# Opening phase of the first block: seven key/value units share the grouped pass with uneven piece sizes, and the input scaling and hi/lo split move off GpSimd

A Trainium2 kernel in raw Bass, reviewed for correctness before it was run.

## The reference

~~~python
import jax, jax.numpy as jnp
from jax import lax
import numpy as np
D_MODEL = 2048
BATCH = 1
SEQ = 256
DEPTH = 1
CTX_LEN = 256
GRID_W = 64
HEAD_DIM = 128
ATT_W = (3 * D_MODEL) // 4
N_Q_HEADS = ATT_W // HEAD_DIM
N_KV_HEADS = 4
Q_PER_KV = N_Q_HEADS // N_KV_HEADS
KV_W = N_KV_HEADS * HEAD_DIM
FNET_W = D_MODEL // 4
N_FNET_GROUPS = 4
FNET_GROUP = FNET_W // N_FNET_GROUPS
ROPE_THETA = 10000.0
ROPE_AXIS_DIM = HEAD_DIM // 2
ROPE_NFREQ = ROPE_AXIS_DIM // 2
Q_BLOCK = 128
EPS = 1e-6
OFF_Q = 0
OFF_K = OFF_Q + ATT_W
OFF_V = OFF_K + KV_W
OFF_ZA = OFF_V + KV_W
OFF_UB = OFF_ZA + ATT_W
OFF_ZB = OFF_UB + FNET_W
OFF_GA = OFF_ZB + FNET_W
OFF_GB = OFF_GA + D_MODEL
IN_W = OFF_GB + D_MODEL
R_ZA = 0
R_UB = OFF_UB - OFF_ZA
R_ZB = OFF_ZB - OFF_ZA
R_GA = OFF_GA - OFF_ZA
R_GB = OFF_GB - OFF_ZA
def _rmsnorm(x, g):
    xf = x.astype(jnp.float32)
    y = xf * lax.rsqrt(jnp.mean(xf * xf, axis=-1, keepdims=True) + EPS)
    return (y * g.astype(jnp.float32)).astype(x.dtype)
def _modulate(h, shift, scale):
    return h * (1 + scale) + shift
def _heads(p, lo, n_heads):
    b, n, _ = p.shape
    return p[..., lo:lo + n_heads * HEAD_DIM].reshape(b, n, n_heads, HEAD_DIM)
def _axial_rope_tables(n_tokens):
    rows = n_tokens // GRID_W
    row_pos = jnp.repeat(jnp.arange(rows, dtype=jnp.float32), GRID_W)
    col_pos = jnp.tile(jnp.arange(GRID_W, dtype=jnp.float32), rows)
    inv = ROPE_THETA ** (-jnp.arange(ROPE_NFREQ, dtype=jnp.float32) / ROPE_NFREQ)
    ang = jnp.stack([row_pos[:, None] * inv, col_pos[:, None] * inv], axis=1)
    return jnp.cos(ang), jnp.sin(ang)
def _rope(x, cos, sin):
    b, n, h, _ = x.shape
    xf = x.astype(jnp.float32).reshape(b, n, h, 2, 2, ROPE_NFREQ)
    x1, x2 = xf[..., 0, :], xf[..., 1, :]
    cc, ss = cos[None, :, None], sin[None, :, None]
    out = jnp.stack([x1 * cc - x2 * ss, x2 * cc + x1 * ss], axis=-2)
    return out.reshape(b, n, h, HEAD_DIM).astype(x.dtype)
def _attention(q, k, v):
    b, n = q.shape[:2]
    nblk = n // Q_BLOCK
    qb = q.reshape(b, nblk, Q_BLOCK, N_KV_HEADS, Q_PER_KV, HEAD_DIM).transpose(1, 0, 2, 3, 4, 5)
    def block(qi):
        s = jnp.einsum('bqhgd,bkhd->bhgqk', qi, k, preferred_element_type=jnp.float32)
        w = jax.nn.softmax(s, axis=-1).astype(v.dtype)
        return jnp.einsum('bhgqk,bkhd->bqhgd', w, v)
    o = lax.map(block, qb)
    return o.transpose(1, 0, 2, 3, 4, 5).reshape(b, n, ATT_W)
def _fourier_mix(u):
    b, n, _ = u.shape
    ug = u.astype(jnp.float32).reshape(b, n, N_FNET_GROUPS, FNET_GROUP)
    y = jnp.fft.fftn(ug, axes=(1, 3), norm="ortho").real
    return y.reshape(b, n, FNET_W).astype(u.dtype)
def _merge(p_rest, attn, w_pa, w_pb, w_o):
    z_a = p_rest[..., R_ZA:R_UB]
    u_b = p_rest[..., R_UB:R_ZB]
    z_b = p_rest[..., R_ZB:R_GA]
    g_a = jax.nn.sigmoid(p_rest[..., R_GA:R_GB])
    g_b = jax.nn.sigmoid(p_rest[..., R_GB:])
    y_a = (attn * jax.nn.silu(z_a)) @ w_pa
    y_b = (_fourier_mix(u_b) * jax.nn.silu(z_b)) @ w_pb
    return (g_a * y_a + g_b * y_b) @ w_o
def first_inputs(seed: int = 0) -> dict:
    key = jax.random.key(seed)
    ks = jax.random.split(key, 16)
    f32 = jnp.float32
    nrm = lambda k, shape, s: jax.random.normal(k, shape, f32) * s
    return {
        "x": nrm(ks[0], (BATCH, SEQ, D_MODEL), 1.0),
        "c": nrm(ks[1], (BATCH, D_MODEL), 1.0),
        "ctx": nrm(ks[2], (BATCH, CTX_LEN, D_MODEL), 1.0),
        "c_ctx": nrm(ks[3], (D_MODEL,), 1.0),
        "w_ada": nrm(ks[4], (DEPTH, D_MODEL, 3 * D_MODEL), D_MODEL ** -0.5),
        "b_ada": nrm(ks[5], (DEPTH, 3 * D_MODEL), 0.01),
        "norm_g": 1.0 + nrm(ks[6], (DEPTH, D_MODEL), 0.01),
        "w_in": nrm(ks[7], (DEPTH, D_MODEL, IN_W), D_MODEL ** -0.5),
        "q_norm_g": 1.0 + nrm(ks[8], (DEPTH, HEAD_DIM), 0.01),
        "k_norm_g": 1.0 + nrm(ks[9], (DEPTH, HEAD_DIM), 0.01),
        "w_proj_a": nrm(ks[10], (DEPTH, ATT_W, D_MODEL), ATT_W ** -0.5),
        "w_proj_b": nrm(ks[11], (DEPTH, FNET_W, D_MODEL), FNET_W ** -0.5),
        "w_out": nrm(ks[12], (DEPTH, D_MODEL, D_MODEL), D_MODEL ** -0.5),
        "final_g": 1.0 + nrm(ks[13], (D_MODEL,), 0.01),
    }
def first_block(x, c, ctx, c_ctx, w_ada, b_ada, norm_g, w_in, q_norm_g, k_norm_g,
              w_proj_a, w_proj_b, w_out, final_g):
    n_lat = x.shape[1]
    cos, sin = _axial_rope_tables(n_lat)
    q_scale = HEAD_DIM ** -0.5
    silu_c = jax.nn.silu(c)
    silu_cc = jax.nn.silu(c_ctx)
    xs, cs = x, ctx
    for l in range(DEPTH):
        last = l == DEPTH - 1
        w_l = w_in[l]
        shift, scale, gate = jnp.split(silu_c @ w_ada[l] + b_ada[l], 3, axis=-1)
        shift_c, scale_c, gate_c = jnp.split(silu_cc @ w_ada[l] + b_ada[l], 3, axis=-1)
        h = _modulate(_rmsnorm(xs, norm_g[l]), shift[:, None], scale[:, None])
        hc = _modulate(_rmsnorm(cs, norm_g[l]), shift_c, scale_c)
        pc_kv = hc @ w_l[:, OFF_K:OFF_ZA]
        kc = _rmsnorm(_heads(pc_kv, 0, N_KV_HEADS), k_norm_g[l])
        vc = _heads(pc_kv, KV_W, N_KV_HEADS)
        p = h @ w_l
        q = _rope(_rmsnorm(_heads(p, OFF_Q, N_Q_HEADS), q_norm_g[l]), cos, sin) * q_scale
        k = _rope(_rmsnorm(_heads(p, OFF_K, N_KV_HEADS), k_norm_g[l]), cos, sin)
        v = _heads(p, OFF_V, N_KV_HEADS)
        attn = _attention(q, jnp.concatenate([k, kc], axis=1), jnp.concatenate([v, vc], axis=1))
        y = _merge(p[..., OFF_ZA:], attn, w_proj_a[l], w_proj_b[l], w_out[l])
        new_xs = xs + gate[:, None] * y
        if not last:
            qc = _rmsnorm(_heads(hc @ w_l[:, OFF_Q:OFF_K], 0, N_Q_HEADS), q_norm_g[l]) * q_scale
            attn_c = _attention(qc, kc, vc)
            yc = _merge(hc @ w_l[:, OFF_ZA:], attn_c, w_proj_a[l], w_proj_b[l], w_out[l])
            cs = cs + gate_c * yc
        xs = new_xs
    return _rmsnorm(xs, final_g)
SB_HEADS = 16
SB_HEAD_DIM = 128
SB_BLOCK = 128
GDN_HEADS = 16
GDN_K_DIM = 128
GDN_V_DIM = 128
GDN_CONV = 4
GDN_CHUNK = 64
D_FF = -(-8 * D_MODEL // (3 * 256)) * 256
D_SB = SB_HEADS * SB_HEAD_DIM
D_GDN_K = GDN_HEADS * GDN_K_DIM
D_GDN_V = GDN_HEADS * GDN_V_DIM
D_GDN_QKV = 2 * D_GDN_K + D_GDN_V
IN_SPLITS = (D_SB, D_SB, D_SB, D_GDN_QKV, D_GDN_V, GDN_HEADS, GDN_HEADS, D_MODEL, D_MODEL)
IN_OFFSETS = tuple(int(o) for o in np.cumsum(IN_SPLITS)[:-1])
D_IN = int(sum(IN_SPLITS))
def _rms(x, w):
    xf = x.astype(jnp.float32)
    return xf * lax.rsqrt(jnp.mean(xf * xf, axis=-1, keepdims=True) + EPS) * w.astype(jnp.float32)
def _l2norm(x):
    return x * lax.rsqrt(jnp.sum(x * x, axis=-1, keepdims=True) + EPS)
def _heads_2(t, n, d):
    b, s, _ = t.shape
    return t.reshape(b, s, n, d).transpose(0, 2, 1, 3)
def _merge_heads(t):
    b, n, s, d = t.shape
    return t.transpose(0, 2, 1, 3).reshape(b, s, n * d)
def _causal_depthwise_conv(x, w):
    return lax.conv_general_dilated(
        x, w[:, None, :].astype(x.dtype), window_strides=(1,), padding=[(GDN_CONV - 1, 0)],
        dimension_numbers=('NWC', 'WIO', 'NWC'), feature_group_count=x.shape[-1])
def _stick_breaking(q, k, v):
    s_len, d = q.shape[2], q.shape[3]
    scale = d ** -0.5
    outs = []
    for i in range(s_len // SB_BLOCK):
        q0 = i * SB_BLOCK
        kend = q0 + SB_BLOCK
        z = jnp.einsum('bhqd,bhkd->bhqk', q[:, :, q0:kend], k[:, :, :kend]) * scale
        causal = jnp.arange(kend)[None, :] < (q0 + jnp.arange(SB_BLOCK))[:, None]
        log_1m = jnp.where(causal, jax.nn.log_sigmoid(-z), 0.0)
        after = lax.cumsum(log_1m, axis=3, reverse=True) - log_1m
        w = jnp.where(causal, jnp.exp(jax.nn.log_sigmoid(z) + after), 0.0)
        outs.append(jnp.einsum('bhqk,bhkd->bhqd', w, v[:, :, :kend]))
    return jnp.concatenate(outs, axis=2)
def _gated_delta_rule(q, k, v, g, beta):
    b, h, s_len, dk = q.shape
    dv = v.shape[-1]
    n, c = s_len // GDN_CHUNK, GDN_CHUNK
    q = q.reshape(b, h, n, c, dk)
    k = k.reshape(b, h, n, c, dk)
    v = v.reshape(b, h, n, c, dv)
    g = g.reshape(b, h, n, c)
    beta = beta.reshape(b, h, n, c)
    gc = jnp.cumsum(g, axis=-1)
    tril = jnp.tril(jnp.ones((c, c), dtype=bool))
    stril = jnp.tril(jnp.ones((c, c), dtype=bool), k=-1)
    diff = gc[..., :, None] - gc[..., None, :]
    decay = jnp.where(tril, jnp.exp(jnp.where(tril, diff, 0.0)), 0.0)
    kk = jnp.einsum('bhnrd,bhnid->bhnri', k, k)
    m = jnp.eye(c, dtype=q.dtype) + jnp.where(stril, beta[..., :, None] * kk * decay, 0.0)
    solve = lambda rhs: lax.linalg.triangular_solve(m, rhs, left_side=True, lower=True, unit_diagonal=True)
    w_v = solve(beta[..., None] * v)
    w_k = solve((beta * jnp.exp(gc))[..., None] * k)
    attn = jnp.einsum('bhnrd,bhnid->bhnri', q, k) * decay
    q_g = q * jnp.exp(gc)[..., None]
    k_dec = k * jnp.exp(gc[..., -1:] - gc)[..., None]
    g_last = jnp.exp(gc[..., -1])
    def step(state, xs):
        w_v_c, w_k_c, q_g_c, attn_c, k_dec_c, g_last_c = xs
        u = w_v_c - jnp.einsum('bhcd,bhde->bhce', w_k_c, state)
        o = jnp.einsum('bhcd,bhde->bhce', q_g_c, state) + jnp.einsum('bhcj,bhje->bhce', attn_c, u)
        state = g_last_c[..., None, None] * state + jnp.einsum('bhcd,bhce->bhde', k_dec_c, u)
        return state, o
    mv = lambda t: jnp.moveaxis(t, 2, 0)
    state0 = jnp.zeros((b, h, dk, dv), dtype=q.dtype)
    _, o = lax.scan(step, state0, (mv(w_v), mv(w_k), mv(q_g), mv(attn), mv(k_dec), mv(g_last)))
    return jnp.moveaxis(o, 0, 2).reshape(b, h, s_len, dv)
def second_inputs(seed: int = 0) -> dict:
    key = jax.random.key(seed)
    ks = jax.random.split(key, 20)
    f32 = jnp.float32
    nrm = lambda k, shape, s: jax.random.normal(k, shape, f32) * s
    gain = lambda k, shape: 1.0 + 0.02 * jax.random.normal(k, shape, f32)
    dt = jnp.exp(jax.random.uniform(ks[10], (DEPTH, GDN_HEADS), f32, np.log(1e-3), np.log(1e-1)))
    return {
        'x': nrm(ks[0], (BATCH, SEQ, D_MODEL), 1.0),
        'c': nrm(ks[1], (BATCH, D_MODEL), 1.0),
        'w_mod': nrm(ks[2], (DEPTH, D_MODEL, 6 * D_MODEL), 0.5 * D_MODEL ** -0.5),
        'b_mod': nrm(ks[3], (DEPTH, 6 * D_MODEL), 0.02),
        'norm1_w': gain(ks[4], (DEPTH, D_MODEL)),
        'w_in': nrm(ks[5], (DEPTH, D_MODEL, D_IN), D_MODEL ** -0.5),
        'q_norm_w': gain(ks[6], (DEPTH, SB_HEAD_DIM)),
        'k_norm_w': gain(ks[7], (DEPTH, SB_HEAD_DIM)),
        'conv_w': nrm(ks[8], (DEPTH, GDN_CONV, D_GDN_QKV), GDN_CONV ** -0.5),
        'a_log': jnp.log(jax.random.uniform(ks[9], (DEPTH, GDN_HEADS), f32, 1.0, 16.0)),
        'dt_bias': dt + jnp.log(-jnp.expm1(-dt)),
        'o_norm_w': gain(ks[11], (DEPTH, GDN_V_DIM)),
        'p_a': nrm(ks[12], (DEPTH, D_SB, D_MODEL), D_SB ** -0.5),
        'p_b': nrm(ks[13], (DEPTH, D_GDN_V, D_MODEL), D_GDN_V ** -0.5),
        'w_out': nrm(ks[14], (DEPTH, D_MODEL, D_MODEL), D_MODEL ** -0.5),
        'norm2_w': gain(ks[15], (DEPTH, D_MODEL)),
        'w_gate': nrm(ks[16], (DEPTH, D_MODEL, D_FF), D_MODEL ** -0.5),
        'w_up': nrm(ks[17], (DEPTH, D_MODEL, D_FF), D_MODEL ** -0.5),
        'w_down': nrm(ks[18], (DEPTH, D_FF, D_MODEL), D_FF ** -0.5),
    }
def second_block(x, c, w_mod, b_mod, norm1_w, w_in, q_norm_w, k_norm_w, conv_w, a_log, dt_bias,
              o_norm_w, p_a, p_b, w_out, norm2_w, w_gate, w_up, w_down):
    f32 = jnp.float32
    bsz, s_len, _ = x.shape
    h = x.astype(f32)
    c_act = jax.nn.silu(c.astype(f32))
    for l in range(DEPTH):
        mod = c_act @ w_mod[l].astype(f32) + b_mod[l].astype(f32)
        shift1, scale1, gate1, shift2, scale2, gate2 = [t[:, None, :] for t in jnp.split(mod, 6, axis=-1)]
        u = _rms(h, norm1_w[l]) * (1.0 + scale1) + shift1
        proj = u @ w_in[l].astype(f32)
        qa, ka, va, qkv_b, z_b, b_b, a_b, gate_a, gate_b = jnp.split(proj, IN_OFFSETS, axis=-1)
        qa = _rms(_heads_2(qa, SB_HEADS, SB_HEAD_DIM), q_norm_w[l])
        ka = _rms(_heads_2(ka, SB_HEADS, SB_HEAD_DIM), k_norm_w[l])
        va = _heads_2(va, SB_HEADS, SB_HEAD_DIM)
        o_a = _merge_heads(_stick_breaking(qa, ka, va))
        qkv_b = jax.nn.silu(_causal_depthwise_conv(qkv_b, conv_w[l]))
        qb, kb, vb = jnp.split(qkv_b, (D_GDN_K, 2 * D_GDN_K), axis=-1)
        qb = _l2norm(_heads_2(qb, GDN_HEADS, GDN_K_DIM)) * (GDN_K_DIM ** -0.5)
        kb = _l2norm(_heads_2(kb, GDN_HEADS, GDN_K_DIM))
        vb = _heads_2(vb, GDN_HEADS, GDN_V_DIM)
        beta = jax.nn.sigmoid(b_b).transpose(0, 2, 1)
        g = (-jnp.exp(a_log[l].astype(f32)) * jax.nn.softplus(a_b + dt_bias[l].astype(f32))).transpose(0, 2, 1)
        o_b = _gated_delta_rule(qb, kb, vb, g, beta)
        o_b = _rms(o_b, o_norm_w[l]) * jax.nn.silu(_heads_2(z_b, GDN_HEADS, GDN_V_DIM))
        o_b = _merge_heads(o_b)
        merged = (jax.nn.sigmoid(gate_a) * (o_a @ p_a[l].astype(f32))
                  + jax.nn.sigmoid(gate_b) * (o_b @ p_b[l].astype(f32)))
        h = h + gate1 * (merged @ w_out[l].astype(f32))
        u = _rms(h, norm2_w[l]) * (1.0 + scale2) + shift2
        ff = jax.nn.silu(u @ w_gate[l].astype(f32)) * (u @ w_up[l].astype(f32))
        h = h + gate2 * (ff @ w_down[l].astype(f32))
    return h.astype(x.dtype)
def setup_inputs(seed=0):
    out = dict(first_inputs(seed))
    for name, value in second_inputs(seed + 1).items():
        if name != "x":
            out[name + "_2"] = value
    return out
def reference(
    x, c, ctx, c_ctx, w_ada, b_ada, norm_g, w_in, q_norm_g, k_norm_g, w_proj_a, w_proj_b, w_out,
    final_g, c_2, w_mod_2, b_mod_2, norm1_w_2, w_in_2, q_norm_w_2, k_norm_w_2, conv_w_2,
    a_log_2, dt_bias_2, o_norm_w_2, p_a_2, p_b_2, w_out_2, norm2_w_2, w_gate_2, w_up_2,
    w_down_2,
):
    x = first_block(
        x, c, ctx, c_ctx, w_ada, b_ada, norm_g, w_in, q_norm_g, k_norm_g, w_proj_a, w_proj_b,
        w_out, final_g,
    )
    return second_block(
        x, c_2, w_mod_2, b_mod_2, norm1_w_2, w_in_2, q_norm_w_2, k_norm_w_2, conv_w_2, a_log_2,
        dt_bias_2, o_norm_w_2, p_a_2, p_b_2, w_out_2, norm2_w_2, w_gate_2, w_up_2, w_down_2,
    )
_drawn_inputs = setup_inputs
def setup_inputs(seed=0):
    import zlib
    import numpy as np
    out = dict(_drawn_inputs(seed))
    spreads = {}
    factors = {'ctx': 3.473,
     'b_ada': 8.0,
     'norm_g': 8.0,
     'q_norm_g': 8.0,
     'k_norm_g': 8.0,
     'final_g': 5.395,
     'b_mod_2': 2.756,
     'norm1_w_2': 8.0,
     'q_norm_w_2': 26.307,
     'k_norm_w_2': 28.749,
     'o_norm_w_2': 8.0,
     'norm2_w_2': 8.0}
    for name, (base, spread) in spreads.items():
        noise = np.random.default_rng([zlib.crc32(name.encode()), seed]).standard_normal(out[name].shape)
        drawn = base * np.exp(spread * noise) if base else spread * noise
        out[name] = __import__('jax').numpy.asarray(drawn.astype(out[name].dtype))
    for name, factor in factors.items():
        out[name] = (out[name] * factor).astype(out[name].dtype)
    return out
~~~

## The kernel before

This version passed the check below.

Parts that the change does not touch are left out, as marked.

~~~python
from collections import deque
from contextlib import ExitStack
import numpy as np
import concourse.bass as bass
from concourse import mybir
ACT = mybir.ActivationFunctionType
ALU = mybir.AluOpType
AX = mybir.AxisListType
F32 = mybir.dt.float32
F32R = mybir.dt.float32r
BF16 = mybir.dt.bfloat16
I32 = mybir.dt.int32
EPS = 1e-6
QS = 128 ** -0.5
NR, NH, NL = 7, 5, 4
HEADS = 5
S_PLACE = (1, 7), (1, 7), (2, 7), (2, 15), (3, 7), (3, 11), (3, 15), (4, 11), (4, 15), (4, 15)
V_LATE, Z_LATE = 1, 1
R_Q, R_GATE, R_OUT, R_MIX, R_PROJ, R_FF = 1.08, 1.08, 1.0, 0.3, 1.0, 1.0
CALLS = 4
MARGIN = 1.2
AHEAD = 3
LOADS = 8
C_C, C_CC, C_C2, C_BADA, C_NG, C_FG, C_BMOD, C_N1, C_N2 = 0, 16, 32, 48, 96, 112, 128, 224, 240
C_QG, C_KG, C_QN, C_KN, C_ON, C_SEL, C_EPS, C_E2, C_CONV = 256, 257, 258, 259, 260, 261, 263, 264, 272
N_COLS = C_CONV + 192
M_SX, M_AX, M_SC, M_AC, M_GATE, M_MOD, M_A1, M_A2, M_ON, M_FG = 0, 1, 2, 3, 4, 5, 11, 12, 13, 14
K_ID, K_ONE, K_CT, K_ST, K_DFT, K_CS = 0, 128, 256, 512, 768, 1792
N_K1 = 2048
K_TRI, K_TRII, K_MASK, K_M1, K_MNEG, K_SBM = 256, 384, 512, 1280, 1536, 1792
N_K2 = 1920
class Count:
    def __init__(self, handle):
        self.handle, self.value = handle, 0
    def add(self, n, when):
        self.value += n
        return [(self, self.value, when)]
def expected(tokens):
    return max((t[2] for t in tokens), default=0.0)
class Queue:
    def __init__(self, done, tail):
        self.ops, self.done, self.seen, self.time, self.tail = [], done, {}, 0.0, tail
    def wait(self, tokens):
        self.time = max(self.time, expected(tokens))
        for count, value, _ in tokens:
            if self.seen.get(count, 0) < value:
                self.seen[count] = value
                self.ops.append((count, value))
    def put(self, fn, needs, tell=True, cost=0.1):
        self.wait(needs)
        self.time += cost
        if not tell:
            self.ops.append(fn)
            return None
        count = self.done
        self.ops.append(lambda e: fn(e).then_inc(count.handle, 1))
# ... lines 57 to 65 left out
class Store:
# ... lines 67 to 70 left out
    def take(self):
        while len(self.free) <= self.reserve:
            yield None
        return self.free.popleft()
# ... lines 75 to 82 left out
def block_kernel(nc, src, out):
    es = ExitStack()
    sem = lambda name: Count(es.enter_context(nc.semaphore(name)))
# ... lines 86 to 88 left out
    RAW = [place(f"raw{i}", [128, 1024], F32, at + 4096 * i) for i in range(NR)]
    at += 4096 * NR
    HI = [place(f"whi{i}", [128, 1024], F32R, at + 4096 * i) for i in range(NH)]
    at += 4096 * NH
    LO = [place(f"wlo{i}", [128, 1024], F32R, at + 4096 * i) for i in range(NL)]
    at += 4096 * NL
    a_h = at
    HL = place("act", [128, 2, 2, 16, 256], F32R, at)
    H, L = HL[:, 0, :, :, :], HL[:, 1, :, :, :]
    at += 65536
    a_c = at
    XC = place("xc", [128, 16, 512], F32, a_c)
    KT = place("k_t", [128, 4, 512], F32, a_c)
    V = place("v_tok", [128, 4, 512], F32, a_c + 8192)
    PB = [place(f"prob{i}", [128, 2, 512], F32, a_c + 16384 + 4096 * i) for i in range(2)]
    PTB = [place(f"prob_t{i}", [128, 4, 256], F32, a_c + 24576 + 4096 * i) for i in range(2)]
    MHL = place("m_act", [128, 2, 16, 256], F32R, a_c)
    MH, ML = MHL[:, 0, :, :], MHL[:, 1, :, :]
    XS = place("xs", [128, 16, 256], F32, a_h + 16384)
    TX2 = [place(f"tx2_{i}", [128, 512], F32, a_c + 2048 * i) for i in range(4)]
    TX = [place(f"tx{i}", [128, 256], F32, a_c + 8192 + 1024 * i) for i in range(8)]
    MA = place("merge_a", [128, 16, 256], F32, a_c)
    OB = place("out_b", [128, 16, 256], F32, a_c + 16384)
    HR = place("h_res", [128, 16, 256], F32, a_c + 16384)
    FHL = place("ff_act", [128, 2, 6, 256], F32R, a_c)
    FH, FL = FHL[:, 0, :, :], FHL[:, 1, :, :]
    at += 32768
    ACC = place("acc", [128, 2048], F32, at)
# ... lines 117 to 120 left out
    KB = place("kb", [128, 256], BF16, a_k + 1024 + 4 * (N_K2 - 256))
    at += 8192
    COLS = place("cols", [128, N_COLS], F32, at)
    at += 4 * N_COLS
    MOD = place("mod", [128, 16, 16], F32, at)
    at += 1024
    ONER = place("one_r", [128, 128], F32R, at + 384)
    CS = place("c_split", [128, 16, 4], F32R, at)
    CA = place("c_act", [128, 2, 16], F32, at + 256)
    TRIR = place("tri_r", [128, 128], F32R, at + 384 + 512)
    at += 384 + 1024
    BETA = place("beta", [128, 2, 16], F32, at)
    G = place("g", [128, 2, 16], F32, at + 128)
    GB = place("g_bias", [128, 3, 16], F32, at + 256)
    EA = place("ea", [128, 16], F32, at + 448)
    DTB = place("dtb", [128, 16], F32, at + 512)
    at += 576
    SM = [place(f"small{i}", [128, 8], F32, at + 32 * i) for i in range(32)]
# ... lines 139 to 147 left out
    PS = [es.enter_context(nc.psum_tensor(f"ps{i}", [128, 512], F32)) for i in range(8)]
    spill = src["spill"]
    scratch = src["scratch"]
    PE, AC, DV, GP, SP = (Queue(sem(n), tail) for n, tail in
                          (("pe", 0.22), ("act", 0.12), ("dve", 0.12), ("pool", 0.02), ("sp", 0.1)))
    raw_in = [sem(f"raw_in{i}") for i in range(NR)]
    banks = Store(PS)
# ... lines 155 to 174 left out
    def ln_table():
        if table[0] != "ln":
            table[0] = "ln"
            AC.put(lambda e: e.preload_act_table_set("natural_log_exp_and_others"), [], tell=False, cost=1.28)
    def act(o, i, func, needs, scale=1.0, bias=None, accum=None):
        kw = {"scale": scale}
        load = 0.0
        if func == ACT.Ln:
            ln_table()
        elif func == ACT.Tanh and table[0] != "tanh":
            table[0], load = "tanh", 1.29
        if bias is not None:
            kw["bias"] = bias
        if accum is not None:
            kw["accum_out"] = accum
        cost = load + (0.05 if psum(i) else 0.11) + size(o) / 1210 + 0.09 * (column(scale) + column(bias) + (accum is not None))
        return AC.put(lambda e: e.activation(o, i, func, **kw), needs, cost=cost)
    def copy(o, i, needs, scale=1.0):
# ... lines 193 to 195 left out
    def tt(o, a, b, op, needs, q=None):
        return (q or DV).put(lambda e: e.tensor_tensor(o, a, b, op), needs, cost=max(0.4, size(o) * 0.0036) if q else 0.07 + size(o) * 0.00104)
    def ts(o, a, s1, op0, needs, s2=None, op1=None, q=None):
        cost = 0.4 if q else (0.07 + 0.06 * column(s1) + size(o) * (0.00104 if psum(a) else 0.00052))
        if op1 is None:
# ... lines 201 to 213 left out
    def dma(o, i, count, needs=(), q=None):
# ... lines 215 to 218 left out
        return count.add(16, q.time + 2.0)
    def lo_part(o, full, hi, needs):
        return tt(o, full, hi.bitcast(F32), ALU.subtract, needs)
    def hop(tokens):
        if expected(tokens) > PE.time + 0.05:
            yield [(c, v, when - MARGIN) for c, v, when in tokens]
    def split(kt, s, full, needs, scale=1.0):
# ... lines 226 to 229 left out
        if scale == 1.0:
            u = lo_part(l, full, h, needs + t)
        else:
            u = stt(l, full, scale, h.bitcast(F32), ALU.mult, ALU.subtract, needs + t)
        return t + u
    def mm_hi(u, w, rhs, first, needs):
        x, xh, xl = rhs
        if u.width == 512:
            mm(u.out, w, xl, first, False, needs)
            mm(u.out, w, xh, False, False)
        else:
            mm(both(u.bank[:, :]), w, x, first, False, needs)
    def mm_lo(u, w, rhs, last, needs, tell):
        o = u.out if u.width == 512 else u.bank[:, 256:512]
        return mm(o, w, rhs[1], False, last, needs, tell=tell)
    def join(bank, tok):
# ... lines 246 to 253 left out
    U, W = pair(0), pair(1)
    def rsqrt_cols(y, v, t, needs):
        k = ts(y.bitcast(I32), v.bitcast(I32), -0.5, ALU.mult, needs, float(0x5F3759DF), ALU.add, q=GP)
        for _ in range(3):
            k = tt(t, y, y, ALU.mult, k, q=GP)
            k = tt(t, t, v, ALU.mult, k, q=GP)
            k = ts(t, t, -0.5, ALU.mult, k, 1.5, ALU.add, q=GP)
            k = tt(y, y, t, ALU.mult, k, q=GP)
        return k
    def rsqrt_apart(y, v, w, needs):
# ... lines 264 to 315 left out
    class Unit:
        def __init__(self, width, rhs, after, gate=None):
            self.width, self.rhs, self.after, self.gate = width, rhs, after, gate
            self.bank = None
        @property
        def out(self):
            return self.bank[:, :].rearrange("p (s t) -> p s t", s=2)
    def add(item):
        stream.append(item)
    def gemm(name, weights, pieces, rhs, after, width=256, kt0=0, gate=None):
        u = Unit(width, rhs, after, gate)
        k = 0
        n = sum(pieces)
        for p in pieces:
            add({"kind": "G", "src": weights(k, p), "cols": 128 * p, "unit": u,
                 "kts": list(range(k, k + p)), "last": n - 1, "kt0": kt0})
            k += p
        return u
# ... lines 334 to 349 left out
    def prepare(i):
        it = stream[i]
        kind = it["kind"]
        if kind in "GSB":
# ... lines 354 to 359 left out
            t = copy(hi, raw, it["in"] + (pe_free["hi", n - NH] if n >= NH else []))
            u = lo_part(lo, raw, hi, it["in"] + t + (pe_free["lo", n - NL] if n >= NL else []))
            it["hi"], it["lo"] = t, u
            raw_free[it["raw"]] = t + u
        elif kind == "M":
# ... lines 365 to 369 left out
            if kt == 0:
                t = ts(a, raw, w, ALU.mult, it["in"] + state.get(key, []) + state["c_act"])
            else:
                t = stt(a, raw, w, a, ALU.mult, ALU.add, it["in"] + state[key])
            state[key] = t
            raw_free[it["raw"]] = t
        elif kind == "F":
# ... lines 377 to 382 left out
            t = copy(hi[:, :], a, state[key] + pe_free["hi", n - NH])
            u = lo_part(lo[:, :], a, hi[:, :], t + pe_free["lo", n - NL])
            it["hi"], it["lo"] = t, u
            state[key] = t + u
    state = {}
    def piece(it):
# ... lines 389 to 393 left out
        elif kind in "SBF":
            it["pe"](it)
        if kind in "GSBF":
            step()
# ... lines 398 to 401 left out
            if x[1] is not None:
                return x
            rest()
            n += 1
            assert n < 2000, "operand is never queued"
    def run_gemm(it):
        u = it["unit"]
        n = it["n"]
        hi, lo = HI[n % NH], LO[n % NL]
        if u.bank is None:
            n_ = 0
            while u.gate and not u.gate():
                rest()
                n_ += 1
                assert n_ < 2000, "gate stays shut"
            u.bank, free = grab_bank()
            PE.wait(free)
        PE.wait(it["hi"])
        count = 0
        for j, kt in enumerate(it["kts"]):
            x, needs = ready(u.rhs, it["kt0"] + kt)
            mm_hi(u, hi[:, 128 * j:128 * j + 128], x, kt == 0, needs)
            count += 2
            if count >= CALLS:
                step()
                count = 0
        last = None
        for j, kt in enumerate(it["kts"]):
            x, needs = u.rhs(it["kt0"] + kt)
            w = lo[:, 128 * j:128 * j + 128]
            end = j == len(it["kts"]) - 1
            last = mm_lo(u, w, x, kt == it["last"], it["lo"], end)
            count += 1
            if count >= CALLS and not end:
                step()
                count = 0
        pe_free[("hi", n)] = pe_free[("lo", n)] = last
        if it["kts"][-1] == it["last"]:
            u.after(u.bank, last)
    def together(units, weights, groups=((0, 4), (4, 4), (8, 4), (12, 4))):
        units = [Unit(*u) for u in units]
        out = []
        for k, n in groups:
            m = 2 if n == 4 else 3
            out.append([{"kind": "B", "src": weights(i, m, slice(128 * k, 128 * k + 128 * n)), "shape": m, "cols": 128 * m * n,
                         "pe": run_group, "units": units[i:i + m], "kts": range(k, k + n)} for i in range(0, len(units), m)])
        return out
    def run_group(it):
        n = it["n"]
        hi, lo = HI[n % NH], LO[n % NL]
        last = None
        at = 0
        for u in it["units"]:
            if it["kts"][0] == 0:
                u.bank, free = grab_bank()
                PE.wait(free)
            for kt in it["kts"]:
                x, needs = ready(u.rhs, kt)
                w = slice(at, at + 128)
                mm_hi(u, hi[:, w], x, kt == 0, needs + it["hi"])
                last = mm_lo(u, lo[:, w], x, kt == 15, it["lo"], kt == it["kts"][-1])
                at += 128
            if kt == 15:
                u.after(u.bank, last)
            step()
        pe_free[("hi", n)] = pe_free[("lo", n)] = last
    def flow():
        n = len(stream)
        for i in range(-LOADS, n):
            if 0 <= i + LOADS < n:
                issue(i + LOADS)
            first = i >= 0 and stream[i]["kind"] == "X"
            if first:
                piece(stream[i])
            if 0 <= i + AHEAD < n:
                prepare(i + AHEAD)
            if i >= 0 and not first:
                piece(stream[i])
        stream.clear()
    l_cols, l_k1, l_k2, l_misc, l_spill = (sem(n) for n in ("l_cols", "l_k1", "l_k2", "l_misc", "l_spill"))
    l_xc = [sem(f"l_xc{i}") for i in range(4)]
    def first_loads():
        state["cols"] = dma(COLS[:, :], src["cols"], l_cols)
    def act_c():
        cols = state["cols"]
        big, _ = t1.free.popleft()
        toks = []
        for i, c in enumerate((C_C, C_CC, C_C2)):
            t = act(big[:, 16 * i:16 * i + 16], col(c, 16), ACT.Tanh, cols, scale=0.5)
            t = stt(big[:, 64 + 16 * i:80 + 16 * i], big[:, 16 * i:16 * i + 16], 1.0, col(c, 16), ALU.add, ALU.mult, t)
            f = big[:, 128 + 16 * i:144 + 16 * i]
            t = ts(f, big[:, 64 + 16 * i:80 + 16 * i], 0.5, ALU.mult, t)
            if i < 2:
                h = CS[:, :, 2 * i]
                a = copy(h, f, t)
                toks += a + lo_part(CS[:, :, 2 * i + 1], f, h, a + t)
            if i != 1:
                j = 0 if i == 0 else 1
                toks += copy(CA[:, j, :], f, t)
        state["c_act"] = toks
        t = tt(MOD[:, M_FG, :], col(C_FG, 16), col(C_FG, 16), ALU.mult, cols)
        ts(MOD[:, M_FG, :], MOD[:, M_FG, :], EPS, ALU.add, t)
        t1.give(big, toks)
    GROUPS = ((0, 2), (2, 2), (4, 4), (8, 4), (12, 4))
    def s_pe(it):
        sec, j, kts = it["sec"], it["j"], it["kts"]
        c = 128 * GROUPS[j][1]
        if kts[0] == 0:
            state["rows", sec], free = grab_bank()
            PE.wait(free)
# ... lines 512 to 516 left out
        for x, w in ((0, HI[n % NH]), (1, LO[n % NL])):
            if x:
                PE.wait(it["lo"])
            for k, kt in enumerate(kts):
                last = mm(b[0:4, 0:c], CS[:, kt, :], w[:, c * k:c * k + c], kt == 0 and x == 0, kt == 15 and x == 1,
                          tell=(kt == kts[-1] and x == 1))
        pe_free[("hi", n)] = pe_free[("lo", n)] = last
        if kts[-1] == 15:
            start(s_cols(j, sec, b, last))
    def s_cols(j, sec, bank, tok):
        k, n = GROUPS[j]
        rows, f = yield from t2.take()
        t = copy(rows[0:4, 0:128 * n], bank[0:4, 0:128 * n], tok + f)
# ... lines 530 to 536 left out
        for s in range(2):
            bias = col(C_BADA + 16 * (1 - sec) + k, n)
            i = bank[:, 0:2 * n].rearrange("p (b s) -> p s b", s=2)[:, s, :]
            slot = (M_AX, M_SX)[sec] + 2 * s
            o = MOD[:, slot, k:k + n]
            t = tt(o, i, bias, ALU.add, last)
            toks += t
            if sec == 0:
                toks += stt(o, o, 1.0, col(C_NG + k, n), ALU.add, ALU.mult, t)
        banks.give(bank, toks)
        state["mod", sec, j] = toks
        if sec == 1:
            start(h_group(j))
    def squares():
        bank, f = yield from banks.take()
        for kt in range(16):
            sq, g = yield from t2.take()
            x = XC[:, kt, :]
            if kt % 2:
                t = tt(sq[:, :], x, x, ALU.mult, state["xc"][kt // 4] + g)
            else:
                t = act(sq[:, :], x, ACT.Square, state["xc"][kt // 4] + g)
            t = mm(bank[:, :], ones, sq[:, :], kt == 0, kt == 15, t + f + state["k1"], tell=True)
            t2.give(sq, t)
        state["squares"] = bank, t
    def norm_in():
        bank, t = state["squares"]
        v, f = yield from t2.take()
        yield t
        t = ts(v[:, :], bank[:, :], 1.0 / 2048, ALU.mult, t + f, EPS, ALU.add)
        banks.give(bank, t)
        y, f = yield from t2.take()
        w, f2 = yield from t2.take()
        r = yield from rsqrt_apart(y[:, :], v[:, :], w[:, :], t + f + f2)
        t2.give(v, r)
        t2.give(w, r)
        state["r_in"] = y, r
        scale_x(0)
    def tiles_of(j):
        return range(GROUPS[j][0], sum(GROUPS[j]))
    def scale_x(j):
        y, r = state["r_in"]
        for kt in tiles_of(j):
            state["xr", kt] = tt(XC[:, kt, :], XC[:, kt, :], y[:, :], ALU.mult, r, q=GP)
        if j == len(GROUPS) - 1:
            t2.give(y, state["xr", 15])
    operand = {}
    def h_group(j):
        while ("xr", GROUPS[j][0]) not in state:
            yield None
        for kt in tiles_of(j):
            toks = []
            for s in range(2):
                u, f = yield from t1.take()
                a, b = MOD[:, M_AX + 2 * s, kt:kt + 1], MOD[:, M_SX + 2 * s, kt:kt + 1]
                x = XC[:, kt, 256 * s:256 * s + 256]
                needs = state["xr", kt] + state["mod", 0, j] + state["mod", 1, j]
                t = ts(u[:, :], x, a, ALU.mult, f + needs, b, ALU.add)
                h = act(H[:, s, kt, :], x, ACT.Identity, needs, scale=a, bias=b)
                l = tt(L[:, s, kt, :], u[:, :], H[:, s, kt, :].bitcast(F32), ALU.subtract, t + h, q=GP)
                t1.give(u, l)
                toks += h + l
            operand["u", kt] = toks
            yield None
        if j < len(GROUPS) - 1:
            scale_x(j + 1)
        else:
            state["xc_read"] = toks
    def halves(x):
        return x, x[:, 0, :], x[:, 1, :]
    def rhs_u(kt):
        return halves(HL[:, :, 0, kt, :]), operand.get(("u", kt))
    def rhs_both(kt):
        return (None, H[:, :, kt, :], L[:, :, kt, :]), operand.get(("u", kt))
    kv_tok = {}
    def swap_halves(o, i, count, needs):
        dma(o[0:64, :], i[64:128, :], count, needs)
        return dma(o[64:128, :], i[0:64, :], count)
    def k_job(kv, bank, tok):
        sq, f = yield from t2.take()
        t = act(sq[:, :], bank[:, :], ACT.Square, tok + f)
        kg, f = yield from t2.take()
        c = copy(kg[:, :], bank[:, :], f + tok, scale=col(C_KG))
        banks.give(bank, c)
        ks, f = yield from t1.take()
        cnt, fc = yield from swaps.take()
        sw = swap_halves(ks[:, 0:256], kg[:, 0:256], cnt, c + f + fc)
        yield c
        bank, f = yield from banks.take()
        t = mm(bank[:, :], ones, sq[:, :], True, True, t + f, tell=True)
        v = ts(sq[:, :], bank[:, :], 1.0 / 128, ALU.mult, t, EPS, ALU.add)
        banks.give(bank, v)
        y, f = yield from t2.take()
        w, f2 = yield from t2.take()
        r = yield from rsqrt_apart(y[:, :], sq[:, :], w[:, :], v + f + f2)
        t2.give(w, r)
        t2.give(sq, r)
        yield sw
        while "xc_read" not in state:
# ... lines 636 to 646 left out
        kv_tok["k", kv] = a + d
    def v_job(kv, bank, tok):
        vt, f = yield from t2.take()
        c = copy(vt[:, :], bank[:, :], tok + f)
# ... lines 651 to 672 left out
    def q_job(h, bank, tok):
# ... lines 674 to 688 left out
        v, y, w, mx, su = sm[:, 0:2], sm[:, 2:4], sm[:, 4:6], sm[:, 4:6], sm[:, 6:8]
        k = ts(v, bank[:, 0:2], 1.0 / 128, ALU.mult, t + f, EPS, ALU.add)
        banks.give(bank, k)
        t1.give(sq, t)
        r = rsqrt_cols(y, v, w, k)
        r = ts(y, y, QS, ALU.mult, r, q=GP)
        yield sw
        a = tt(qg[:, 0:256], qg[:, 0:256], K1[:, K_CT:K_CT + 256], ALU.mult, c + sw)
# ... lines 697 to 705 left out
        for i in range(2):
# ... lines 707 to 711 left out
            yield from hop(m)
            e = act(p[:, i, :], bank[:, :], ACT.Exp, m + fp, scale=y[:, i:i + 1], bias=mx[:, i:i + 1], accum=su[:, i:i + 1])
            banks.give(bank, e)
        t1.give(qg, t)
# ... lines 716 to 718 left out
        for i in range(2):
            n += ts(p[:, i, :], p[:, i, :], v[:, i:i + 1], ALU.mult, k, 0.5, ALU.mult)
        small.give(sm, n)
        yield n
# ... lines 723 to 841 left out
    def boundary1():
# ... lines 843 to 856 left out
        t = mm(other[:, m1], ones, sq[:, m1], False, True, tell=True)
        k = act(y[:, m2], bank[:, m2], ACT.Ln, tn + fy, scale=1.0 / 2048, bias=col(C_E2))
        j = ts(v[:, m2], bank[:, m2], 1.0 / 2048, ALU.mult, k + fv, EPS * EPS, ALU.add)
        banks.give(bank, j)
        root = rsqrt_from(y[:, m2], v[:, m2], w[:, m2], k + j + fw)
        next(root)
        k = ts(v[:, m1], other[:, m1], 1.0 / 2048, ALU.mult, t, EPS, ALU.add)
        banks.give(other, k)
        s1, s0 = state["sec", M_MOD + 1], state["sec", M_MOD]
# ... lines 866 to 878 left out
    def operands(pair, name, x, a, b, r, needs):
        late = None
        for n in range(17):
            if n < 16:
                u, f = yield from t1.take()
                t = stt(u[:, :], x[:, n, :], MOD[:, a, n:n + 1], r, ALU.mult, ALU.mult, needs + f)
                yield from hop(t)
                h = act(pair[0](n), u[:, :], ACT.Identity, t, bias=MOD[:, b, n:n + 1])
            if late:
                n_, u_, h_ = late
                l = stt(pair[1](n_), u_[:, :], MOD[:, b, n_:n_ + 1], pair[0](n_).bitcast(F32), ALU.add, ALU.subtract, h_)
                t1.give(u_, l)
                operand[name, n_] = h_ + l
# ... lines 892 to 902 left out
    def m_sum(it):
# ... lines 904 to 911 left out
        pe_free["hi", n] = pe_free["lo", n] = t
        start(m_keep(it["slot"], 8 * it["half"], it["bias"], b))
    def m_keep(slot, at, bias, b):
        d, f = yield from t2.take()
        for c in range(2):
# ... lines 917 to 926 left out
        o = MOD[:, slot, at:at + 8]
        state["sec", slot] = state.get(("sec", slot), []) + tt(o, o, col(bias + at, 8), ALU.add, done)
    def m_items():
        secs = [(M_GATE, 0, C_BADA + 32, lambda kt, h: src["w_ada"][128 * kt:128 * kt + 128, 4096 + 1024 * h:5120 + 1024 * h])]
        for s in range(6):
            secs.append((M_MOD + s, 1, C_BMOD + 16 * s,
                         lambda kt, h, s=s: src["w_mod"][128 * kt:128 * kt + 128, 2048 * s + 1024 * h:2048 * s + 1024 * h + 1024]))
        for slot, vec, bias, w in secs:
            for kt in range(16):
                for half in range(2):
                    yield {"kind": "M", "src": w(kt, half), "cols": 1024, "vec": vec, "kt": kt, "half": half}
            for half in range(2):
                yield {"kind": "F", "pe": m_sum, "slot": slot, "half": half, "bias": bias}
    m_next = m_items()
    m_credit = [0.0]
    def ms(rate):
        m_credit[0] += rate
        while m_credit[0] >= 1:
            m_credit[0] -= 1
            it = next(m_next, None)
            if it:
                add(it)
    w1 = src["w1"]
    tile1 = lambda n: lambda k, p: w1[n, :, 128 * k:128 * k + 128 * p]
    def load_first():
        state["k1"] = dma(K1[:, 0:256], src["k1"][:, 0:256], l_k1)
        state["xc"] = [dma(XC[:, 4 * i:4 * i + 4, :], src["xc"][:, 4 * i:4 * i + 4, :], l_xc[i]) for i in range(4)]
        state["one_r"] = copy(ONER[:, :], ones, state["k1"])
    def load_k1():
        state["k1"] = dma(K1[:, 256:], src["k1"][:, 256:], l_k1)
    first_loads()
    load_first()
    act_c()
    start(squares())
    settle()
    start(norm_in())
    w_ada = src["w_ada"].rearrange("(k p) n -> p k n", p=128)
    def s_group(j):
        k, n = GROUPS[j]
        c, m = 128 * n, 8 // n
        return [{"kind": "S", "src": w_ada[:, kt:kt + m, off:off + c], "shape": m, "cols": 1024, "pe": s_pe, "sec": sec, "j": j,
                 "kts": range(kt, kt + m)} for sec, off in ((0, 2048 + 128 * k), (1, 128 * k)) for kt in range(0, 16, m)]
    k_group = together([(512, rhs_both, lambda b, t, i=i: start((k_job if i < 4 else v_job)(i % 4, b, t))) for i in range(6)],
                       lambda i, m, w: w1[12 + i:12 + i + m, :, w].rearrange("u p c -> p u c"), GROUPS)
    k_group_pieces = iter([x for g in k_group for x in g])
    for j in range(len(GROUPS)):
        for i, x in enumerate(s_group(j)):
            add(x)
            for g, p in S_PLACE:
                if (g, p) == (j, i):
                    add(next(k_group_pieces))
    add({"kind": "L", "run": load_k1})
    stream.extend(k_group_pieces)
    HALVES = (8, 8)
    for i in range(2):
        gemm(f"v{i}", tile1(18 + i), HALVES, rhs_both, lambda b, t, i=i: start(v_job(2 + i, b, t)), width=512)
        ms(R_Q)
    for h in range(12):
        gemm(f"q{h}", tile1(h), HALVES, rhs_u, lambda b, t, h=h: start(q_job(h, b, t)))
        ms(R_Q)
        gemm(f"za{h}", tile1(20 + h), HALVES, rhs_u, lambda b, t, h=h: start(silu_job(("za", h), b, t)))
        ms(R_Q)
    for g in range(4):
        gemm(f"ub{g}", tile1(32 + g), HALVES, rhs_u, lambda b, t, g=g: start(fourier_job(g, b, t)))
        ms(R_Q)
        gemm(f"zb{g}", tile1(36 + g), HALVES, rhs_u, lambda b, t, g=g: start(silu_job(("zb", g), b, t)))
        ms(R_Q)
    tile_p = lambda n: lambda k, p: src["w_proj"][n, :, 128 * k:128 * k + 128 * p]
    tile_pb = lambda n: lambda k, p: src["w_proj"][n, :, 128 * (12 + k):128 * (12 + k) + 128 * p]
    def gates1(n):
        gemm(f"ga{n}", tile1(40 + n), HALVES, rhs_u, lambda b, t, n=n: start(tanh_job(("ga", n), b, t)))
        ms(R_GATE)
        gemm(f"gb{n}", tile1(56 + n), HALVES, rhs_u, lambda b, t, n=n: start(tanh_job(("gb", n), b, t)))
        ms(R_GATE)
    def projs1(n):
        gemm(f"pa{n}", tile_p(n), (6, 6), rhs_p, lambda b, t, n=n: start(gated_job(("ga", n), b, t, merge1_a(n))))
        ms(R_GATE)
        gemm(f"pb{n}", tile_pb(n), (4,), rhs_p, lambda b, t, n=n: start(gated_job(("gb", n), b, t, merge1_b(n))), kt0=12)
    for n in range(2):
        gates1(n)
    for n in range(16):
        projs1(n)
        if n + 2 < 16:
            gates1(n + 2)
    def reload_x():
        settle()
        v = src["xc"].rearrange("p k (s t) -> p k s t", s=2)
        needs = state["p_last"]
        state["xs_in"] = dma(XS[:, :, :], v[:, :, 0, :], l_misc, needs)
    def last_proj():
        state["p_last"] = PE.mark()
        reload_x()
    add({"kind": "X", "run": last_proj})
    tile_o = lambda w: lambda n: lambda k, p: src[w][n, :, 128 * k:128 * k + 128 * p]
    add({"kind": "X", "run": ln_table})
    for n in range(16):
        gemm(f"out{n}", tile_o("w_out")(n), HALVES, rhs_m, lambda b, t, n=n: start(out1_job(n, b, t)))
        if n < 14:
            ms(R_OUT)
# ... lines 1026 to 1041 left out
    def sb_q(h, bank, tok):
# ... lines 1043 to 1049 left out
        yield from hop(t)
        v = ts(sq[:, :], b2[:, 0:256], 1.0 / 128, ALU.mult, t, EPS, ALU.add)
        banks.give(b2, v)
        y, f = yield from t1.take()
# ... lines 1054 to 1061 left out
    def sb_k(h, bank, tok):
# ... lines 1063 to 1072 left out
        sm, f = yield from small.take()
        k = ts(sm[:, 0:2], b2[:, 0:2], 1.0 / 128, ALU.mult, t + f, EPS, ALU.add)
        banks.give(b2, k)
        t1.give(sq, t)
        r = rsqrt_cols(sm[:, 2:4], sm[:, 0:2], sm[:, 4:6], k)
        r = ts(sm[:, 2:4], sm[:, 2:4], QS, ALU.mult, r, q=GP)
        gate_tile["kg", h] = kg, c
        gate_tile["rk", h] = sm, r
# ... lines 1081 to 1091 left out
    def sb_main(h):
# ... lines 1093 to 1115 left out
        k = act(l_, l_, ACT.Exp, k, scale=-1.0)
        k = act(l_, l_, ACT.Ln, k, bias=one)
        yield k
        s, f = yield from t2.take()
        sl, f2 = yield from t2.take()
        h_, s_ = rounded(s)[:, 0:384], rounded(sl)[:, 0:384]
        a = stt(sl[:, 0:384], z_, 0.0, l_, ALU.max, ALU.add, k + f2)
        u = stt(z_, z_, 0.0, l_, ALU.min, ALU.subtract, k)
        t2.give(l, u)
        yield a
        b = copy(h_, sl[:, 0:384], a + f)
        yield from hop(b)
        a = lo_part(s_, sl[:, 0:384], h_, b + a)
        yield a
        bank, f = yield from banks.take()
# ... lines 1131 to 1137 left out
        yield from hop(t)
        u = tt(z_, z_, bank[:, 0:384], ALU.subtract, t + u)
        banks.give(bank, u)
        yield from hop(u)
# ... lines 1142 to 1167 left out
    def ba_job(bank, tok):
# ... lines 1169 to 1181 left out
        b = act(BETA[:, :, :], v[:, :, 0:16], ACT.Tanh, tok, scale=0.5)
        b = ts(BETA[:, :, :], BETA[:, :, :], 0.5, ALU.mult, b, 0.5, ALU.add)
        k = f + b + state["k2"]
        for i in range(2):
# ... lines 1186 to 1188 left out
        a = act(e, e, ACT.Exp, a, scale=-1.0)
        a = act(e, e, ACT.Ln, a, bias=one)
        k = stt(l, x, 0.0, e, ALU.max, ALU.add, a)
        for i in range(2):
# ... lines 1193 to 1211 left out
    def conv_job(h, x, bank, tok):
        if x == 0:
            state["kq", h] = yield from t2.take()
        xp, f = yield from t2.take()
        z = GP.put(lambda e: e.memset(xp[:, 0:4], 0.0), f)
        yield from hop(tok + f)
        c = copy(xp[:, 4:260], bank[:, 0:256], tok + f)
# ... lines 1219 to 1222 left out
        banks.give(bank, c)
        k = ts(y[:, :], xp[:, 4:260], tap(3), ALU.mult, c + f)
        for j in (2, 1, 0):
            yield k
# ... lines 1227 to 1254 left out
    def inverse(h, l, c):
        cut = lambda v, s: v.rearrange("p (m o s) -> p m o s", o=2, s=s)
        tm, f = yield from t1.take()
        k = tt(both(tm[:, :]), two(l[:, 0:128]), both(k2(K_M1, 256)), ALU.mult, c + f)
        k = tt(both(tm[:, :]), two(ident), both(tm[:, :]), ALU.subtract, k)
        x, f = yield from t1.take()
        xk = flip_blocks(x[:, :], tm[:, :], k + f)
        tk = flip_blocks(tm[:, 0:128], picked(x, 2, 1), xk)
        pm, pk = yield from t1.take()
        for n in range(6):
# ... lines 1265 to 1275 left out
            yield from hop(t)
            xk = tt(picked(x, s), picked(x, s), cut(bank[:, 0:128], s), ALU.subtract, t)
            banks.give(bank, xk)
            if n < 4:
# ... lines 1280 to 1298 left out
    def gdn_main(h):
# ... lines 1300 to 1337 left out
        t1.give(sq, k)
        k = ts(v, v, 0.25, ALU.mult, k, EPS, ALU.add)
        r = rsqrt_cols(y, v, w, k)
        rk, rq, fq = s1[:, 4:6], s1[:, 6:8], s1[:, 0:2]
        r = tt(c1, rk, BETA[:, :, h], ALU.mult, r + state["gb"], q=GP)
        r = ts(c1, c1, 0.25, ALU.mult, r, q=GP)
        r2 = tt(c2, c1, rk, ALU.mult, r, q=GP)
        r3 = tt(ik, v[:, 1:2], rk[:, 1:2], ALU.mult, r, q=GP)
        tr = ts(fq, rq, 0.5 * QS, ALU.mult, r3, q=GP)
        sa, f = yield from t2.take()
        sb, f2 = yield from t1.take()
# ... lines 1349 to 1387 left out
        yield from hop(t)
        k = tt(vv[:, 128:256], vv[:, 128:256], bank[:, 0:128], ALU.subtract, t + c)
        banks.give(bank, k)
        yield k
# ... lines 1392 to 1411 left out
        f2c, vc, wc, yc = s2[:, 2:4], s2[:, 4:6], s2[:, 6:8], s1[:, 2:4]
        k = tt(f2c, fq, fq, ALU.mult, a + tr, q=GP)
        k = tt(vc, f2c, so, ALU.mult, k, q=GP)
        k = ts(vc, vc, 1.0 / 128, ALU.mult, k, EPS, ALU.add, q=GP)
        k = rsqrt_cols(yc, vc, wc, k)
        k = tt(yc, yc, fq, ALU.mult, k, q=GP)
        yield from hop(k)
        for i in range(2):
# ... lines 1420 to 1507 left out
    def boundary2():
# ... lines 1509 to 1515 left out
        w, fw = t1.free.popleft()
        j = act(y[:, :], bank[:, 0:256], ACT.Ln, t + fy, scale=1.0 / 2048, bias=eps)
        k = ts(acc[:, :], bank[:, 0:256], 1.0 / 2048, ALU.mult, j, EPS, ALU.add)
        banks.give(bank, k)
        root = rsqrt_from(y[:, :], acc[:, :], w[:, :], j + k + fw)
# ... lines 1521 to 1562 left out
    def enter2():
        load_k2()
        more_tiles()
        state["on"] = ts(MOD[:, M_ON, 0:1], col(C_ON), 0.5, ALU.mult, [])
    add({"kind": "X", "run": boundary1})
    add({"kind": "X", "run": enter2})
    def gate_a(n):
        gemm(f"ga{n}", tile2(112 + n), HALVES, rhs_u, lambda b, t, n=n: start(tanh_job(("ga2", n), b, t)))
        ms(R_PROJ)
    def proj_a(n):
        def after(b, t, n=n):
            start(pa_job(n, b, t))
            if n == 15:
                state["pa_done"] = t
                start(ob_job())
        gemm(f"pa{n}", tile_o("p_a")(n), HALVES, rhs_oa, after)
        ms(R_PROJ)
    def stick(h, x):
# ... lines 1581 to 1586 left out
        if h < 16:
            gemm(f"{'qkv'[x]}a{h}", tile2(16 * x + h), HALVES, rhs_u, after)
            ms(R_MIX)
    def delta(h, x):
# ... lines 1591 to 1623 left out
    LEAD = 5
# ... lines 1625 to 1640 left out
    LEAD = 6
# ... lines 1642 to 1696 left out
def _constants():
# ... lines 1698 to 1702 left out
    pos = np.stack([np.repeat(np.arange(4.0), 64), np.tile(np.arange(64.0), 4)])
# ... lines 1704 to 1764 left out
def kernel(**inputs):
# ... lines 1766 to 1770 left out
    src = {k: nc.dram_tensor("in_" + k, v.shape, F32, kind="ExternalInput").ap() for k, v in arrays.items()}
    src["spill"] = nc.dram_tensor("spill", (128, 16, 256), F32).ap()
    src["scratch"] = nc.dram_tensor("scratch", (16, 256), F32).ap()
    out = nc.dram_tensor("out_0_dram", (2048, 256), F32, kind="ExternalOutput").ap()
# ... lines 1775 to 1778 left out
~~~

## The change

The opening phase interleaves key/value projections with the modulation GEMMs so that TensorE has work while modulated activations arrive. This version puts seven of the eight key/value units in that interleaved pass instead of six. `together` takes explicit piece sizes, and `S_PLACE` spreads the pieces over the modulation stream. Scaling by the inverse norm goes to VectorE, and both the full-precision and the rounded modulated value come from ScalarE, so GpSimd leaves the critical chain.

~~~diff
--- before.py
+++ after.py
@@ -1,4 +1,5 @@
+import itertools
 from collections import deque
 from contextlib import ExitStack
 import numpy as np
 import concourse.bass as bass
@@ -13,9 +14,10 @@
 EPS = 1e-6
 QS = 128 ** -0.5
 NR, NH, NL = 7, 5, 4
 HEADS = 5
-S_PLACE = (1, 7), (1, 7), (2, 7), (2, 15), (3, 7), (3, 11), (3, 15), (4, 11), (4, 15), (4, 15)
+S_PLACE = (1, 3), (1, 5), (1, 7), (2, 7), (2, 11), (2, 15), (3, 3), (3, 7), (3, 11), (3, 15), (4, 3), (4, 7), (4, 15), (4, 15)
+KV_FIRST = 7
 V_LATE, Z_LATE = 1, 1
 R_Q, R_GATE, R_OUT, R_MIX, R_PROJ, R_FF = 1.08, 1.08, 1.0, 0.3, 1.0, 1.0
 CALLS = 4
 MARGIN = 1.2
@@ -437,15 +439,16 @@
                 count = 0
         pe_free[("hi", n)] = pe_free[("lo", n)] = last
         if it["kts"][-1] == it["last"]:
             u.after(u.bank, last)
-    def together(units, weights, groups=((0, 4), (4, 4), (8, 4), (12, 4))):
+    def together(units, weights, groups=((0, 4), (4, 4), (8, 4), (12, 4)), parts=None):
         units = [Unit(*u) for u in units]
         out = []
         for k, n in groups:
-            m = 2 if n == 4 else 3
+            counts = parts[n] if parts else [2] * (len(units) // 2)
             out.append([{"kind": "B", "src": weights(i, m, slice(128 * k, 128 * k + 128 * n)), "shape": m, "cols": 128 * m * n,
-                         "pe": run_group, "units": units[i:i + m], "kts": range(k, k + n)} for i in range(0, len(units), m)])
+                         "pe": run_group, "units": units[i:i + m], "kts": range(k, k + n)}
+                        for m, i in zip(counts, itertools.accumulate(counts, initial=0))])
         return out
     def run_group(it):
         n = it["n"]
         hi, lo = HI[n % NH], LO[n % NL]
@@ -576,9 +579,9 @@
         return range(GROUPS[j][0], sum(GROUPS[j]))
     def scale_x(j):
         y, r = state["r_in"]
         for kt in tiles_of(j):
-            state["xr", kt] = tt(XC[:, kt, :], XC[:, kt, :], y[:, :], ALU.mult, r, q=GP)
+            state["xr", kt] = tt(XC[:, kt, :], XC[:, kt, :], y[:, :], ALU.mult, r)
         if j == len(GROUPS) - 1:
             t2.give(y, state["xr", 15])
     operand = {}
     def h_group(j):
@@ -590,11 +593,13 @@
                 u, f = yield from t1.take()
                 a, b = MOD[:, M_AX + 2 * s, kt:kt + 1], MOD[:, M_SX + 2 * s, kt:kt + 1]
                 x = XC[:, kt, 256 * s:256 * s + 256]
                 needs = state["xr", kt] + state["mod", 0, j] + state["mod", 1, j]
-                t = ts(u[:, :], x, a, ALU.mult, f + needs, b, ALU.add)
+                yield from hop(needs)
                 h = act(H[:, s, kt, :], x, ACT.Identity, needs, scale=a, bias=b)
-                l = tt(L[:, s, kt, :], u[:, :], H[:, s, kt, :].bitcast(F32), ALU.subtract, t + h, q=GP)
+                t = act(u[:, :], x, ACT.Identity, f + needs, scale=a, bias=b)
+                yield from hop(t)
+                l = lo_part(L[:, s, kt, :], u[:, :], H[:, s, kt, :], t + h)
                 t1.give(u, l)
                 toks += h + l
             operand["u", kt] = toks
             yield None
@@ -965,10 +970,11 @@
         k, n = GROUPS[j]
         c, m = 128 * n, 8 // n
         return [{"kind": "S", "src": w_ada[:, kt:kt + m, off:off + c], "shape": m, "cols": 1024, "pe": s_pe, "sec": sec, "j": j,
                  "kts": range(kt, kt + m)} for sec, off in ((0, 2048 + 128 * k), (1, 128 * k)) for kt in range(0, 16, m)]
-    k_group = together([(512, rhs_both, lambda b, t, i=i: start((k_job if i < 4 else v_job)(i % 4, b, t))) for i in range(6)],
-                       lambda i, m, w: w1[12 + i:12 + i + m, :, w].rearrange("u p c -> p u c"), GROUPS)
+    k_group = together([(512, rhs_both, lambda b, t, i=i: start((k_job if i < 4 else v_job)(i % 4, b, t))) for i in range(KV_FIRST)],
+                       lambda i, m, w: w1[12 + i:12 + i + m, :, w].rearrange("u p c -> p u c"), GROUPS,
+                       {2: (3, 1, 3), 4: (2, 2, 1, 2)})
     k_group_pieces = iter([x for g in k_group for x in g])
     for j in range(len(GROUPS)):
         for i, x in enumerate(s_group(j)):
             add(x)
@@ -977,10 +983,10 @@
                     add(next(k_group_pieces))
     add({"kind": "L", "run": load_k1})
     stream.extend(k_group_pieces)
     HALVES = (8, 8)
-    for i in range(2):
-        gemm(f"v{i}", tile1(18 + i), HALVES, rhs_both, lambda b, t, i=i: start(v_job(2 + i, b, t)), width=512)
+    for i in range(KV_FIRST, 8):
+        gemm(f"v{i}", tile1(12 + i), HALVES, rhs_both, lambda b, t, i=i: start(v_job(i - 4, b, t)), width=512)
         ms(R_Q)
     for h in range(12):
         gemm(f"q{h}", tile1(h), HALVES, rhs_u, lambda b, t, h=h: start(q_job(h, b, t)))
         ms(R_Q)
~~~

## The check

The check is the build for the chip, then a run in the instruction-level simulator with its race detector on. The run must end, and the outputs must be finite and agree with the reference within bounds. The ways it can end:

A. it passes
B. a data race: two accesses to the same memory (SBUF, PSUM or DRAM) that nothing orders, a PSUM bank conflict among them
C. a semaphore race: a wait that different increments can meet, or an increment or clear that is not ordered with a wait and can change what the wait sees
D. deadlock or hang: instructions wait on each other for ever, whether the build finds the cycle, the simulator stops, or the run times out
E. NaN or inf turns up in an output or on the way
F. wrong values: finite, but they differ from the reference by more than the check allows
G. a read of memory that was never written or still holds another tile's data, or an access out of bounds
H. the build refuses the kernel: no space, an operand or instruction that the hardware rules do not allow, or a check of the builder such as low-precision accumulation
I. the chip stops the program with an error

## The review, before the run

**PSUM banks.** This is the tightest resource. `run_group` grabs a bank per unit at `kts[0] == 0` and keeps it until `kt == 15`. Seven units hold 7 of 8 banks from S group 1 to the end of the pass, which leaves one bank for `state["rows", sec]` and `s_cols`.
- At (1,7), units 0–3 hold 4 banks and `s_cols(1,1)` may hold 1. That leaves 3 free for units 4–6, an exact fit.
- From then on each section's `rows` grab must wait for the previous `s_cols` to run `banks.give(bank, toks)`. `s_cols` depends only on PE, its copy, a `t2` tile and the small matmuls, so it makes progress while the grab waits.
- Part of `s_cols` is not shown. If it releases the rows bank and takes another, the next section could steal the last one. Section ends fall at pieces 3 and 7 of group 1 and at 7 and 15 of groups 2–4. `S_PLACE` has a key/value piece at every one, so `s_cols` is stepped before the next grab.
- The squares bank is returned early in `norm_in`.

**Piece counts.** Parts (3,1,3) for two groups and (2,2,1,2) for three give 3+3+4+4+4 = 18 pieces. `S_PLACE` has 14 entries, and `stream.extend` takes the last four. Group g's pieces are placed only after S group g has finished, so `ready` never waits on modulation that comes later in the stream.

**Indexing.** `accumulate(counts, initial=0)` yields starts 0,3,4 and 0,2,4,5, and `zip` drops the final 7. Piece widths are 768, 256, 1024 and 512, all within the 1024-column slots. Unit 6 reads tile 18 and runs `v_job(2)`. The remaining gemm reads `tile1(19)` and runs `v_job(3)`. Both match the former mapping. A piece with `shape` 1 is new; its source is `[128, 1, c]`, and the view in the loader is not shown.

**Other callers of `together`.** The default is now `[2] * (len(units) // 2)`. It equals the old split for an even unit count with groups of four. An odd count would lose a unit, but no such caller is visible.

**XC.** `scale_x` now writes in place on DV after `r`. `r` depends on the last squares matmul, and in-order PE places that after every `sq` read of XC. `h` and `t` on ACT wait for `state["xr", kt]`. `y` goes back after `xr` 15, the last DV reader.

**Reuse of XC by KT and V.** `xc_read` holds `h + l` for kt 15. `l` waits on `t + h`, and ACT counts in order, so every XC read is covered although the reader changed engines.

**u, H and L.** `t` waits on `f`, the token of the tile's last use. `l` reads `u` and `H` after `t + h`. `t1.give(u, l)` orders the next writer. PE waits on `h + l` for both halves through `operand`.

**Deadlock on chip.** Every wait names a token from an operation already emitted, so in-order queues cannot form a cycle. The hi/lo distance holds: the piece prepared 3 ahead needs the piece 5 slots earlier for hi and the piece 4 slots earlier for lo, both already executed. Raw-slot recycling is unchanged.

**Tile pools.** `h_group` holds one `t1` tile at a time across its `hop` waits. The key jobs start in the same pairs as before. `v_job(2)` starts a little sooner and visibly takes one `t2` tile.

**Numerics.** `u` and `H` now come from the same ScalarE affine, so `u - H` is the rounding residue of one value. The Trainium skill's page "ScalarE: Activation LUTs" says scale and bias are applied as one fused multiply-add with a single rounding, and lists identity at a 1-ULP budget. `lo_part` with an F32R output on DV is already used for weights.

The least trusted place is the single spare PSUM bank between `rows` and `s_cols` while seven units are open.

A 0.84, B 0.02, C 0.01, D 0.05, E 0.005, F 0.03, G 0.01, H 0.03, I 0.005

Forecast: A

## The result

The version read memory that it had not written, or went out of bounds.

~~~text
RuntimeError: Attempt to read data for sbuf tensor mod_96 (id: 53) accessed memory that's partially uninitialized
~~~

## The repair

A later version passed the same check. Against the failing version:

~~~diff
--- before.py
+++ after.py
@@ -980,19 +980,19 @@
             add(x)
             for g, p in S_PLACE:
                 if (g, p) == (j, i):
                     add(next(k_group_pieces))
     add({"kind": "L", "run": load_k1})
     stream.extend(k_group_pieces)
     HALVES = (8, 8)
     for i in range(KV_FIRST, 8):
         gemm(f"v{i}", tile1(12 + i), HALVES, rhs_both, lambda b, t, i=i: start(v_job(i - 4, b, t)), width=512)
-        ms(R_Q)
+        ms(2 * R_Q)
     for h in range(12):
         gemm(f"q{h}", tile1(h), HALVES, rhs_u, lambda b, t, h=h: start(q_job(h, b, t)))
         ms(R_Q)
         gemm(f"za{h}", tile1(20 + h), HALVES, rhs_u, lambda b, t, h=h: start(silu_job(("za", h), b, t)))
         ms(R_Q)
     for g in range(4):
         gemm(f"ub{g}", tile1(32 + g), HALVES, rhs_u, lambda b, t, g=g: start(fourier_job(g, b, t)))
         ms(R_Q)
         gemm(f"zb{g}", tile1(36 + g), HALVES, rhs_u, lambda b, t, g=g: start(silu_job(("zb", g), b, t)))
~~~

## Why

**The fault.** The key/value loop went from `for i in range(2):` to `for i in range(KV_FIRST, 8):` with `KV_FIRST = 7`, so it makes one trip instead of two. Its body also holds `ms(R_Q)`, so one such call disappears with the trip. That call does not concern the key/value units. It adds credit for the modulation work from `m_items`, one item per whole credit.

**What the credit must buy.** Each section in `m_items` yields 16 × 2 = 32 items of kind "M" and then two of kind "F", one per half, so 34 items. The sections come in the order `M_GATE`, `M_MOD + 0`, `M_MOD + 1`, and so on. `boundary1` takes `state["sec", M_MOD + 1], state["sec", M_MOD]`, so the first three sections must be finished by then: 3 × 34 = 102 items. Item 101 is the "F" for half 0 of `M_MOD + 1`, and item 102 is the "F" for half 1.

**The count before the change**, over the visible calls ahead of `boundary1`:
- v loop 2, q and za 24, ub and zb 8, `gates1` 16 × 2 = 32, `projs1` 16. That is 82 calls at 1.08, or 88.56.
- out loop: 14 calls at 1.0 (`if n < 14`).
- The sum is 102.56, so 102 items. The last one is added after `out13`.

**After the change** there are 81 calls at 1.08, or 87.48. With 14 more the sum is 101.48, so 101 items. Item 102 can only be added by an `ms` call that follows `boundary1` in the stream.

**How the message comes about.** `m_keep` writes `o = MOD[:, slot, at:at + 8]`, with `at` equal to 0 or 8. Before `boundary1`, columns 0–7 of slot `M_MOD + 1` get written and columns 8–15 do not.

The guard does not catch this. `state["sec", slot] = state.get(("sec", slot), []) + ...` creates the key at the first half. The lookup in `boundary1` therefore succeeds with half of the tokens, and no wait covers the missing half. A read over the slot then meets eight written and eight unwritten columns, which fits "partially uninitialized" on the tensor placed as "mod".

**The repair.** Its only line is `ms(2 * R_Q)` in the one-trip loop. It adds 2.16, the same as two calls of 1.08, and brings the sum back to 102.56 and 102 items. Item 102 is again in the stream before `boundary1`. This cures the fault, because the missing data is now produced and its token is in the list. It stays a hand-tuned count with 0.56 of an item to spare, and nothing shown asserts that a section is complete.

The uneven pieces in `together`, the new `S_PLACE`, `scale_x` on VectorE and the new split in `h_group` are all unchanged in the version that passed. They did not cause the failure.

**Not settled.** The tool message names the tensor but no instruction, and the code in `boundary1` that uses the slot lies in lines that are left out, so it is not known which access was refused. The count also supposes that the omitted lines before `boundary1` make no further `ms` call. The exact fall from 102 to 101 and the one-line repair both support that.

## On a chip

It would do harm on a chip: the later code would use whatever bytes lay in columns 8–15 of slot `M_MOD + 1`, half of one modulation vector of the second block, and no wait would delay it until they were computed. The output would most likely be wrong. This rests on the code (`m_keep`, `boundary1` and the credit count); no chip run is shown.

## The review in hindsight

The review missed the fault and gave G 0.01. The check that stopped short is under "Indexing": "The remaining gemm reads `tile1(19)` and runs `v_job(3)`. Both match the former mapping." Those sentences are true, but the review checked the gemm in the shortened loop and passed over the second statement of the same body, `ms(R_Q)`. It assumed without checking that the trip count mattered only to the key/value units. The review never mentions `ms`, `m_items` or `MOD` slot `M_MOD + 1`.

What would have shown it is printed: `ms` adds to `m_credit`, `m_items` gives 34 items per section, and `boundary1` asks for the second and third sections, which come after the first in the order of `m_items`. Summing the visible rates gives 102.56 before and 101.48 after, against a need of 102.

A second step was sound for its purpose but could not show it: "Every wait names a token from an operation already emitted". That bears on deadlock, but says nothing of a token list that is short. The line `state.get(("sec", slot), []) + ...` shows the key exists after one half.

## What to carry to other kernels

When a loop changes its trip count, list every statement in the body, and check what each one feeds besides the main work, such as a credit or pacing call for another stream. Add up the paced items that reach the stream before their first consumer and compare with the number it needs, in whole items. A token list that grows by parts under one key is no proof that all parts were issued, so a lookup that succeeds can still leave data unwritten.
